# A change to a kernel

A Trainium2 kernel in raw Bass. Each change is traced through the code before it is run; then its result is given, and at the end why.

## The inputs

From the reference program:

~~~python
D_MODEL = 1024
BATCH = 1
SEQ = 1024
DEPTH = 1
N_ATT_HEADS = 8
ATT_HEAD_DIM = 128
KV_LORA = 256
IDX_HEADS = 8
IDX_DIM = 64
TOPK_MAX = 256
Q_BLOCK = 128
N_RET_HEADS = 4
RET_QK_DIM = 128
RET_V_DIM = 256
RET_CHUNK = 128
N_GROUPS = 4
EXPERTS_PER_GROUP = 4
N_EXPERTS = N_GROUPS * EXPERTS_PER_GROUP
EXPERT_FF = 256
TOP_K_EXPERTS = 2
EPS = 1e-6
ATT_Q_W = N_ATT_HEADS * ATT_HEAD_DIM
RET_QK_W = N_RET_HEADS * RET_QK_DIM
RET_V_W = N_RET_HEADS * RET_V_DIM
SPLITS = (ATT_Q_W, KV_LORA, IDX_HEADS * IDX_DIM, IDX_DIM, IDX_HEADS,
          RET_QK_W, RET_QK_W, RET_V_W, RET_V_W, D_MODEL, D_MODEL)
IN_WIDTH = sum(SPLITS)
kernel_name = "hybrid_dsa_retention_hmoe_block"
_drawn_inputs = setup_inputs
def setup_inputs(seed: int = 0) -> dict:
    key = jax.random.key(seed)
    ks = jax.random.split(key, 24)
    L = DEPTH
    f32 = jnp.float32
    def nrm(k, shape, fan_in):
        return jax.random.normal(k, shape, f32) * (fan_in ** -0.5)
    def gain(k, shape):
        return 1.0 + 0.02 * jax.random.normal(k, shape, f32)
    return {
        "x": jax.random.normal(ks[0], (BATCH, SEQ, D_MODEL), f32),
        "norm1_g": gain(ks[1], (L, D_MODEL)),
        "w_in": nrm(ks[2], (L, D_MODEL, IN_WIDTH), D_MODEL),
        "kv_norm_g": gain(ks[3], (L, KV_LORA)),
        "w_kv_up": nrm(ks[4], (L, KV_LORA, 2 * ATT_HEAD_DIM), KV_LORA),
        "q_norm_g": gain(ks[5], (L, ATT_HEAD_DIM)),
        "k_norm_g": gain(ks[6], (L, ATT_HEAD_DIM)),
        "idx_k_norm_g": gain(ks[7], (L, IDX_DIM)),
        "ret_norm_g": gain(ks[8], (L, N_RET_HEADS, RET_V_DIM)),
        "w_att_branch": nrm(ks[9], (L, ATT_Q_W, D_MODEL), ATT_Q_W),
        "w_ret_branch": nrm(ks[10], (L, RET_V_W, D_MODEL), RET_V_W),
        "w_out": nrm(ks[11], (L, D_MODEL, D_MODEL), D_MODEL),
        "norm2_g": gain(ks[12], (L, D_MODEL)),
        "w_group_router": nrm(ks[13], (L, D_MODEL, N_GROUPS), D_MODEL),
        "b_group_router": 0.01 * jax.random.normal(ks[14], (L, N_GROUPS), f32),
        "w_expert_router": nrm(ks[15], (L, D_MODEL, N_EXPERTS), D_MODEL),
        "b_expert_router": 0.01 * jax.random.normal(ks[16], (L, N_EXPERTS), f32),
        "w_exp_gate": nrm(ks[17], (L, N_EXPERTS, D_MODEL, EXPERT_FF), D_MODEL),
        "w_exp_up": nrm(ks[18], (L, N_EXPERTS, D_MODEL, EXPERT_FF), D_MODEL),
        "w_exp_down": nrm(ks[19], (L, N_EXPERTS, EXPERT_FF, D_MODEL), EXPERT_FF),
    }
def setup_inputs(seed=0):
    import zlib
    import numpy as np
    out = dict(_drawn_inputs(seed))
    spreads = {}
    factors = {'kv_norm_g': 4.135,
     'q_norm_g': 4.737,
     'k_norm_g': 7.95,
     'ret_norm_g': 21.436,
     'b_group_router': 15.638,
     'b_expert_router': 45.068,
     'norm2_g': 6.763}
    for name, (base, spread) in spreads.items():
        noise = np.random.default_rng([zlib.crc32(name.encode()), seed]).standard_normal(out[name].shape)
        drawn = base * np.exp(spread * noise) if base else spread * noise
        out[name] = __import__('jax').numpy.asarray(drawn.astype(out[name].dtype))
    for name, factor in factors.items():
        out[name] = (out[name] * factor).astype(out[name].dtype)
    return out
~~~

## The kernel

This version passes the check below. Parts that the changes do not touch are left out, as marked.

~~~python
from contextlib import ExitStack
import numpy as np
import concourse.bass as bass
from concourse import mybir
ALU = mybir.AluOpType
ACT = mybir.ActivationFunctionType
F32 = mybir.dt.float32
F32R = mybir.dt.float32r
I32 = mybir.dt.int32
U32 = mybir.dt.uint32
X = mybir.AxisListType.X
P = 128
S = 1024
D = 1024
NT = S // P
KT = D // P
HA, DH = 8, 128
# ... lines 18 to 21 left out
NG, EPG, NE, FF = 4, 4, 16, 256
# ... lines 23 to 48 left out
K_TI = K_P4 + NG
NTILE = S * 2 // P + NE - 1
NX = 4
K_SI = K_TI + 32
K_TOK = K_SI + HA
K_IO = K_TOK + 2 * NT
K_SEL = K_IO + P
K_END = K_SEL + NG + NE
# ... lines 57 to 59 left out
def constants():
# ... lines 61 to 78 left out
    c[:, K_TOK:K_TOK + 2 * NT] = np.tile(np.arange(NT) * float(P), 2)[None, :] + p + 1
# ... lines 80 to 87 left out
        self.at = {}
    def use(self, name, bank, n=1):
        before = sorted({self.released[b] for b in range(bank, bank + n)} - {None})
# ... lines 91 to 93 left out
        self.at[name] = (bank, self.count[bank], before)
# ... lines 95 to 99 left out
    def wait_full(self, eng, name):
        eng.wait_ge(self.full[self.at[name][0]], self.at[name][1])
# ... lines 102 to 118 left out
class Step:
    def __init__(self, n):
        self.n, self.half, self.parity = n, n // 2, n % 2
# ... lines 122 to 125 left out
    def reached(self, n):
        return self.n >= n
# ... lines 128 to 130 left out
def program(nc, w, scratch, out):
    ctx = ExitStack()
    with ctx:
        def sem(name):
            return ctx.enter_context(nc.semaphore(name))
        base = (nc.sbuf_base + 63) // 64 * 64
        place = [base]
        def sb(name, shape, dt=F32, at=None):
            n = 4 * int(np.prod(shape[1:]))
            off = place[0] if at is None else at
            if at is None:
                place[0] += (n + 31) // 32 * 32
            assert off + n <= nc.sbuf_usable_end, (name, off + n, nc.sbuf_usable_end)
            return nc.alloc_sbuf_tensor_at(name, shape, dt, offset=off)
        cst = sb("cst", [P, K_END])
        gains = sb("gains", [P, 64])
        small = sb("small", [P, 512])
        owner = sb("owner", [P, 32], I32)
        fresh = sb("fresh", [P, 32], I32)
        token = sb("token", [P, 32], U32)
# ... lines 151 to 153 left out
        nt_at = place[0]
# ... lines 155 to 165 left out
        w_up = sb("w_up", [P, 2, 2 * DH])
# ... lines 167 to 171 left out
        ps = ctx.enter_context(nc.psum_tensor("ps", [P, 8 * BANK], F32))
# ... lines 173 to 186 left out
        rqT = [r1t(f"rqT{i}", [P, S], i * S) for i in range(2)]
        rkT = r1t("rkT", [P, S], 2048)
# ... lines 189 to 194 left out
        rT = r1t("rT", [P, S], 17408)
# ... lines 196 to 198 left out
        qst0 = [r1t(f"qst0_{t}", [P, BANK], at) for t, at in
                enumerate([i * BANK for i in range(2)] + [3072 + i * BANK for i in range(4)] + [7168 + i * BANK for i in range(2)])]
        qst1 = [None, None] + [r1t(f"qst1_{i}", [P, BANK], at) for i, at in
                               enumerate((6144, 3072, 3072 + BANK, 9216, 9216 + BANK, 9216 + 2 * BANK))]
        q_sq = [r1t(f"q_sq{i}", [P, 4, DH], 7168 + i * BANK) for i in range(2)]
        qrow = [r1t(f"qrow{i}", [P, HA, DH], i * D) for i in range(2)]
        qT_hi = [r1t(f"qT_hi{i}", [P, HA, P], 2048 + i * D, F32R) for i in range(2)]
        qT_lo = [[sb(f"qT_lo{2 * i + g}", [P, 4, P], F32R, at=at) for g, at in enumerate(pair)] for i, pair in enumerate(
            [(wr_at + 4 * BANK * (NR - 1), wr_at + 4 * BANK * (NR + NH - 1)),
             (wr_at + 4 * BANK * (NR + 2 * NH - 1), r1 + 4 * 18432)])]
        prob = [r1t(f"prob{i}", [P, S], 4096 + i * S) for i in range(4)]
        pT = r1t("pT", [P, NT, 2, 4 * P], 8192)
        aT = [r1t(f"aT{i}", [P, HA, P], 16384 + i * D) for i in range(2)]
        sig = [r1t(f"sig{i}", [P, 4, S], i * 4096) for i in range(4)]
        a_raw = [sb(f"a_raw{i}", [P, S], at=v_at + i * 4096) for i in range(2)]
        a_hi = [sb(f"a_hi{i}", [P, S], F32R, at=dist_at + i * 4096) for i in range(2)]
        a_lo = [sb(f"a_lo{i}", [P, S], F32R, at=dist_at + 8192 + i * 4096) for i in range(2)]
        w_raw += [sb(f"w_raw{NR + i}", [P, BANK], at=v_at + i * 4 * BANK) for i in range(NE_RAW)]
        s2_kept = [r1t(f"s2_{i}", [P, BANK], 16384 + i * BANK) if i < 5 else sb(f"s2_{i}", [P, BANK], at=up_at + (i - 5) * 4 * BANK)
                   for i in range(8)]
        f_sum = [sb(f"f_sum{i}", [P, 4, BANK], at=dist_at + i * 16 * BANK) for i in range(2)]
        h_sb = r1t("h_sb", [P, NT, D], 0)
        xres = r1t("xres", [P, NT, D], 8192)
        g2b = r1t("g2b", [P, D], 16384)
        w_rt = r1t("w_rt", [P, KT, 32], 17408)
# ... lines 224 to 235 stand in the diff
        p_lo = sb("p_lo", [P, 2 * NT], F32R, at=r1 + 4 * 18896)
        hot = sb("hot", [P, 2 * NT, P], F32R, at=dist_at + 4 * (16 * NT * NE + (NT + 1) * NE))
        W3 = 3 * 4 * BANK
        e_raw = [sb(f"e_raw{i}", [P, W3], at=nt_at + i * 4 * W3) for i in range(2)]
        e_x = [sb(f"e_x{i}", [P, D], at=nt_at + 8 * W3 + i * 4 * D if i < 2 else wr_at + 16 * W3 + 16 * D + 16 * FF + (i - 2) * 4 * D)
               for i in range(NX)]
        e_y = [sb(f"e_y{i}", [P, D], at=nt_at + 8 * W3 + 8 * D + i * 4 * D) for i in range(2)]
# ... lines 243 to 245 left out
        x_hi = [sb(f"x_hi{i}", [P, KT, P], F32R, at=e_at + i * 4 * D) for i in range(2)]
        x_lo = [sb(f"x_lo{i}", [P, KT, P], F32R, at=e_at + (2 + i) * 4 * D) for i in range(2)]
        gated = sb("gated", [P, FF], at=e_at + 16 * D)
        arow = sb("arow", [P, FF], at=e_at + 16 * D + 4 * FF)
        at_hi = sb("at_hi", [P, 2, P], F32R, at=e_at + 16 * D + 8 * FF)
        at_lo = sb("at_lo", [P, 2, P], F32R, at=e_at + 16 * D + 12 * FF)
        ident = cst[:, K_ID:K_ID + P]
# ... lines 253 to 278 left out
        xres_in, h_stored = [sem(f"xres_in{t}") for t in range(NT)], sem("h_stored")
        rt_in, h_half_sq, h_sq, h_rstd, n2_done, n2_stored = (sem(n) for n in ("rt_in", "h_half_sq", "h_sq", "h_rstd", "n2_done", "n2_stored"))
        h_gained = [sem(f"h_gained{c}") for c in range(2)]
        g_shift, g_exp, e_shift, e_exp = (sem(n) for n in ("g_shift", "g_exp", "e_shift", "e_exp"))
        chosen, ranked, owner_done = sem("chosen"), sem("ranked"), sem("owner_done")
        hot_done, token_done, fresh_done = sem("hot_done"), sem("token_done"), sem("fresh_done")
        ew_in = [[sem(f"ew_in{i}{j}") for j in range(3)] for i in range(2)]
        ex_in = [sem(f"ex_in{i}") for i in range(NX)]
        ehi_done, elo_done = [sem(f"ehi_done{j}") for j in range(3)], [sem(f"elo_done{j}") for j in range(3)]
# ... lines 288 to 292 left out
        dest_done, p_done2 = sem("dest_done"), sem("p_done2")
        def cols(src, c0, n, at=0):
# ... lines 295 to 313 left out
        for g, src in (("ba", w["w_att"]), ("br", w["w_ret"])):
# ... lines 315 to 317 left out
        number = {name: i for i, (name, _, _) in enumerate(blocks)}
# ... lines 319 to 361 left out
        bk = Banks(full, free)
# ... lines 363 to 365 left out
        for half in range(2):
# ... lines 367 to 373 left out
        for half in range(2):
# ... lines 375 to 448 left out
        def bank(name, n=BANK):
            c = bk.col(name)
            return ps[:, c:c + n]
        def used(c):
            if isinstance(used_at[c], int):
                return chunk_used, used_at[c]
            b, n, _ = bk.at[used_at[c]]
            return full[b], n
# ... lines 457 to 465 left out
        def _(sp):
            def load_chunk(c):
                for slot_at, piece, _, before in raws[c]:
                    if before >= 0:
                        sp.wait_ge(lo_ready, before + 1)
                    for src, row, c0, n, at in piece:
                        sp.dma_start(w_raw[slot_at][:, at:at + n],
                                     src[row * P:(row + 1) * P, c0:c0 + n]).then_inc(w_in[slot_at], 16)
            for t in range(NT):
                sp.dma_start(xin[:, t, :], w["x"][t * P:(t + 1) * P, :]).then_inc(x_in[t], 16)
                if t == 3:
                    sp.dma_start(cst[:], w["cst"]).then_inc(const_in, 16)
                    sp.dma_start(gains[:, 0:NGAIN], w["gains"]).then_inc(const_in, 16)
            for j in range(2):
                sp.dma_start(w_up[:, j, :], w["w_kv_up"][j * P:(j + 1) * P, :]).then_inc(up_in, 16)
# ... lines 481 to 506 left out
            for c in range(first, number["ba0"] * KT):
                load_chunk(c)
            sp.wait_ge(ret_stored, 48 * HR)
            for n, (name, k) in enumerate(act_chunks):
                load_chunk(number["ba0"] * KT + n)
                if n >= 2:
                    sp.wait_ge(a_lo_ready, n - 1)
                else:
                    sp.wait_ge(lo_ready, (number["m7"] + 1) * KT)
                src = att_dram if name[:2] == "ba" else ret_dram
                sp.dma_start(a_raw[n % 2][:], src[k * P:(k + 1) * P, :]).then_inc(a_in[n % 2], 16)
            sp.dma_start(g2b[:], w["norm2_g"].partition_broadcast(P)).then_inc(rt_in, 16)
            sp.dma_start(w_rt[:], w["w_rt"].rearrange("(k p) n -> p k n", p=P)).then_inc(rt_in, 16)
            sp.dma_start(b_rt[:], w["b_rt"].partition_broadcast(P)).then_inc(rt_in, 16)
            for c in range(number["wo0"] * KT, len(chunks)):
                load_chunk(c)
                k = c - number["wo0"] * KT
                if k == 4:
                    sp.wait_ge(mix_lo, 16)
# ... lines 526 to 537 stand in the diff
            sp.wait_ge(owner_done, 1)
            def load_expert(i):
# ... lines 540 to 560 stand in the diff
        @block.tensor
        def _(pe):
            mm, tr = nc.tensor.matmul, nc.tensor.transpose
            def three(out, a, b, first, last, skip=False):
                mm(out, a[0], b[0], start=first, stop=False, skip_group_check=skip)
                mm(out, a[0], b[1], start=False, stop=False, skip_group_check=skip)
                return mm(out, a[1], b[0], start=False, stop=last, skip_group_check=skip)
            def product(name):
                i = number[name]
# ... lines 570 to 572 left out
                for k in range(KT):
# ... lines 574 to 577 left out
                    for f in range(4):
# ... lines 579 to 581 left out
                        fs, ts = slice(f * P, (f + 1) * P), slice(q[1] * BANK, (q[1] + 1) * BANK)
# ... lines 583 to 589 left out
            def gemm(name):
# ... lines 591 to 593 left out
                i = number[name]
# ... lines 595 to 671 left out
            for t in range(2, NT):
# ... lines 673 to 675 left out
                for h in range(HI):
# ... lines 677 to 680 left out
                    for k0 in range(0, nk, BANK):
                        n = min(BANK, nk - k0)
                        qs, ks = slice(t * P, (t + 1) * P), slice(k0, k0 + n)
# ... lines 684 to 746 left out
            for m in range(STEPS + LAG + 4):
# ... lines 748 to 770 left out
                if pv_at(m):
                    t, g, part = pv_at(m)
# ... lines 773 to 856 left out
            for n in range(2 * NT):
                if n % 4 == 0:
                    pe.wait_ge(hot_done, n // 4 + 1)
# ... lines 860 to 862 left out
            def slot_weights():
                name = ("p_slot",)
                pe.wait_ge(p_done2, 1)
                pe.wait_ge(ranked, 1)
                for n in range(2 * NT):
                    last = mm(bank(name, 64), hot[:, n, :], tile_p[:, n].rearrange("p a i -> p (a i)"),
                              start=n == 0, stop=n == 2 * NT - 1)
                bk.filled(last, name)
            def turn_rows(i):
                pe.wait_ge(ex_in[i.n % NX], 16 * (i.n // NX + 1))
                if i.reached(1):
                    pe.wait_ge(exT_lo, i.n)
                for k in range(KT):
                    last = tr(ps[:, B_XT + k * P:B_XT + (k + 1) * P], e_x[i.n % NX][:].rearrange("s (p k) -> s k p", k=KT)[:, k, :], ident)
                last.then_inc(exT_full, 1)
            def gate_up(i):
                b = i.parity
                pe.wait_ge(exT_lo, i.n + 1)
                if i.reached(1):
                    pe.wait_ge(gu_read, i.n)
                for k in range(KT):
                    if k % 4 == 0:
                        pe.wait_ge(elo_done[k // 4], i.n + 1)
                    wk = [e[b][:, k // 4 * 2048:(k // 4 + 1) * 2048].rearrange("p (a k f) -> p k a f", a=2, f=FF)[:, k % 4]
                          for e in (e_hi, e_lo)]
                    last = three(ps[:, B_GU:B_GU + 2 * FF].rearrange("p (a f) -> p a f", a=2),
                                 (x_hi[b][:, k, :], x_lo[b][:, k, :]), wk, k == 0, k == KT - 1)
                last.then_inc(gu_full, 1)
            def turn_act(i):
                pe.wait_ge(gu_read, i.n + 1)
                if i.reached(1):
                    pe.wait_ge(eaT_lo, i.n)
                for k in range(2):
                    last = tr(ps[:, B_AT + k * P:B_AT + (k + 1) * P], arow[:].rearrange("s (p k) -> s k p", k=2)[:, k, :], ident)
                last.then_inc(eaT_full, 1)
            def down(i):
                b = i.parity
                pe.wait_ge(eaT_lo, i.n + 1)
                pe.wait_ge(elo_done[2], i.n + 1)
                if i.reached(1):
                    pe.wait_ge(ey_read, i.n)
                for n in range(2):
                    for k in range(2):
                        ws = slice(4096 + k * D + n * BANK, 4096 + k * D + (n + 1) * BANK)
# ... lines 907 to 914 stand in the diff
                if not (i + 1).reached(NTILE):
                    turn_rows(i + 1)
                if not i.reached(NTILE):
                    gate_up(i)
                if i.reached(1):
                    down(i - 1)
            each_step(work, NTILE)
        @block.scalar
        def _(act):
            seq = Seq(act, s_act)
            A = nc.scalar.activation
            def hi(c):
# ... lines 927 to 933 left out
                if c >= NH:
                    act.wait_ge(*used(c - NH))
# ... lines 936 to 1095 left out
            def out_turn(h):
                for j in range(2):
# ... lines 1098 to 1107 left out
                    rows = ret_dram[(2 * h + j) * P:(2 * h + j + 1) * P, :]
                    if j:
                        for half in range(2):
                            act.dma_start(rows[:, half * BANK:(half + 1) * BANK], dst[half]).then_inc(ret_stored, 16)
                    else:
                        act.dma_start(rows, rT[:]).then_inc(ret_stored, 16)
# ... lines 1114 to 1161 left out
            def a_part(n):
# ... lines 1163 to 1165 left out
                if n >= 2:
                    c = number["ba0"] * KT + n - 2
                    act.wait_ge(*used(c))
# ... lines 1169 to 1171 left out
            def turned_sum(n, k):
                q, at = ((0, 1), (0, 0), (1, 0), (0, 1))[n], f_sum[(1, 0, 0, 1)[n]]
                act.wait_ge(t_built, 4 * (0, 0, 1, 2)[n] + k + 1)
                if n:
                    act.wait_ge(*used(m1 + 8 * n - 1))
# ... lines 1177 to 1236 left out
            for k in range(KT):
                hi(number["wo1a"] * KT + k + NH - 1)
# ... lines 1239 to 1244 left out
            for k in range(KT):
                hi(number["wo1b"] * KT + k + NH - 1)
# ... lines 1247 to 1262 left out
            keep_logits(1)
            for t in range(4, NT):
                norm2(t)
            act.wait_ge(g_shift, 1)
            A(rs[:, 15, 64:64 + NT * NG], rs[:, 15, 64:64 + NT * NG], ACT.Exp).then_inc(g_exp, 1)
            act.wait_ge(e_shift, 1)
# ... lines 1269 to 1275 stand in the diff
                nc.scalar.copy(e_hi[b][:, ws], e_raw[b][:, ws]).then_inc(ehi_done[j], 1)
            def x_part(i):
                act.wait_ge(exT_full, i.n + 1)
                if i.reached(2):
                    act.wait_ge(gu_full, i.n - 1)
                nc.scalar.copy(x_hi[i.parity][:].rearrange("p k q -> p (k q)"), ps[:, B_XT:B_XT + D]).then_inc(exT_hi, 1)
            def rows_out(i):
                act.wait_ge(ey_full, i.n + 1)
                if i.reached(2):
                    act.wait_ge(ey_out[i.parity], 16 * i.half)
                n = tile_at(i)
                A(e_y[i.parity][:], ps[:, B_Y:B_Y + D], ACT.Identity, scale=p_slot[:, n:n + 1]).then_inc(ey_read, 1)
            for j in range(2):
                w_part(Step(0), j)
            act.wait_ge(n2_stored, 16 * NT)
            act.wait_ge(h_stored, 16 * (NT + 1))
            x_part(Step(0))
            def a_part(i):
                act.wait_ge(eaT_full, i.n + 1)
                if i.reached(1):
                    act.wait_ge(ey_full, i.n)
                nc.scalar.copy(at_hi[:].rearrange("p k q -> p (k q)"), ps[:, B_AT:B_AT + FF]).then_inc(eaT_hi, 1)
            act.wait_ge(slot_done, 1)
            def work(i):
                if i.reached(2):
                    rows_out(i - 2)
                if i.reached(1):
                    a_part(i - 1)
                if not (i + 1).reached(NTILE):
# ... lines 1305 to 1308 left out
                if i.reached(1):
                    act.wait_ge(gu_read, i.n)
                A(gated[:], ps[:, B_GU:B_GU + FF], ACT.Silu).then_inc(gu_silu, 1)
# ... lines 1312 to 1317 left out
        def _(dve):
# ... lines 1319 to 1340 left out
            V.tensor_reduce(small[:, 24:32], sq[:, :, KVL:KVL + DI], X, ALU.add).then_inc(kv_sq, 1)
# ... lines 1342 to 1345 left out
            V.tensor_tensor(kvrows[:, :, 0:KVL], kvrows[:, :, 0:KVL], small[:, 32:40].unsqueeze(2).to_broadcast([P, NT, KVL]), ALU.mult).then_inc(ckv_n, 1)
# ... lines 1347 to 1400 left out
            def out_q1():
                for t in range(NT):
                    bk.wait_read(dve, ("q1", t))
                    src = qrow[t][:, 4:8] if t < 2 else qst1[t][:].rearrange("p (h d) -> p h d", d=DH)
                    seq(V.tensor_tensor(q_sq[t % 2][:], src, src, ALU.mult))
                    V.tensor_reduce(small[:, S_QR + HA * t + 4:S_QR + HA * (t + 1)], q_sq[t % 2][:], X, ALU.add).then_inc(q_squares, 1)
# ... lines 1407 to 1411 left out
            for t in range(NT):
                nk = (t + 1) * P
                sc = dist[:, tile_off(t):tile_off(t) + nk]
                if nk <= TOPK:
                    seq(V.tensor_scalar(sc, cst[:, K_REL:K_REL + nk], float(-t * P), None, ALU.add))
                    V.tensor_tensor(sc[:, t * P:], sc[:, t * P:], cst[:, K_CAUS:K_CAUS + P], ALU.add).then_inc(dist_done, 1)
# ... lines 1418 to 1427 left out
                V.scalar_tensor_tensor(sc, cst[:, K_REL:K_REL + nk], float(-t * P), sc, ALU.add, ALU.add).then_inc(dist_done, 1)
# ... lines 1429 to 1464 left out
            def a_part(n):
# ... lines 1466 to 1468 left out
                V.tensor_tensor(a_lo[n % 2][:], a_raw[n % 2][:], a_hi[n % 2][:].bitcast(F32), ALU.subtract).then_inc(a_lo_ready, 1)
# ... lines 1470 to 1546 left out
            def mix(m):
# ... lines 1548 to 1551 left out
                if m >= 1:
# ... lines 1553 to 1555 left out
                    V.tensor_tensor(n_lo[:, f, hs], sig[2 + f // 4][:, f % 4, hs], n_hi[:, f, hs].bitcast(F32),
                                    ALU.subtract).then_inc(mix_lo, 1)
# ... lines 1558 to 1597 left out
            seq(V.memset(ones[:], 1.0))
            seq(V.tensor_scalar(pad_row[:], cst[:, K_REL:K_REL + 1], -1.0, float(S + 1), ALU.mult, ALU.add))
# ... lines 1600 to 1602 left out
            bk.read(V.tensor_tensor(lgt[:], bank(name, NT * (NG + NE)).rearrange("p (t e) -> p t e", e=NG + NE),
                                    small[:, 288:296].unsqueeze(2).to_broadcast([P, NT, NG + NE]), ALU.mult), name)
            bk.wait_read(dve, name)
            seq(V.tensor_tensor(lgt[:, :, 0:NG], lgt[:, :, 0:NG], b_rt[:, 0:NG].unsqueeze(1).to_broadcast([P, NT, NG]), ALU.add))
            def r(i, n=NT * NE):
                return rs[:, i, 0:n]
            def r3(i, n=NE):
                return rs[:, i, 0:NT * n].rearrange("p (t e) -> p t e", e=n)
            def wide(a, n=NE):
                return a.unsqueeze(2).to_broadcast([P, NT, n])
            gl, el = lgt[:, :, 0:NG], r3(1)
            g_prob = rs[:, 15, 64:64 + NT * NG].rearrange("p (t g) -> p t g", g=NG)
            def first_of_max(dst, src, top, pri, n):
                seq(V.tensor_reduce(top, src, X, ALU.max))
                seq(V.tensor_tensor(dst, src, wide(top, n), ALU.is_equal))
                seq(V.tensor_tensor(dst, dst, cst[:, pri:pri + n].unsqueeze(1).to_broadcast([P, NT, n]), ALU.mult))
                seq(V.tensor_reduce(r(15, NT), dst, X, ALU.max))
                seq(V.tensor_tensor(dst, dst, wide(r(15, NT), n), ALU.is_equal))
            first_of_max(r3(0, NG), gl, r(9, NT), K_P4, NG)
            V.tensor_tensor(g_prob, gl, wide(r(9, NT), NG), ALU.subtract).then_inc(g_shift, 1)
            seq(V.tensor_tensor(el, lgt[:, :, NG:], b_rt[:, NG:].unsqueeze(1).to_broadcast([P, NT, NE]), ALU.add))
            seq(V.tensor_scalar(r(2, NT * NG), r(0, NT * NG), 1.0, BIG, ALU.subtract, ALU.mult))
            groups = [r(i).rearrange("p (q e) -> p q e", e=EPG) for i in (1, 3)]
            seq(V.tensor_tensor(groups[1], groups[0], r(2, NT * NG).unsqueeze(2).to_broadcast([P, NT * NG, EPG]), ALU.add))
            first_of_max(r3(4), r3(3), r(10, NT), K_P16, NE)
            seq(V.scalar_tensor_tensor(r(5), r(4), -3 * BIG, r(3), ALU.mult, ALU.add))
            first_of_max(r3(6), r3(5), r(11, NT), K_P16, NE)
            V.tensor_tensor(r(8, NT), r(11, NT), r(10, NT), ALU.subtract).then_inc(e_shift, 1)
            picks = [pre[:, n, 4 * NE:12 * NE] for n in range(3)]
            def shifted(n, d):
                return pre[:, n, (4 - d) * NE:(12 - d) * NE]
            seq(V.tensor_tensor(picks[0], r(4), r(6), ALU.add))
# ... lines 1635 to 1640 stand in the diff
            seq(V.tensor_tensor(rs[:, 0, 0:NE * NT].rearrange("p (e m) -> p e m", m=NT),
                                small[:, 320:336].unsqueeze(2).to_broadcast([P, NE, NT]),
                                cst[:, K_THR:K_THR + NE * NT].rearrange("p (e m) -> p e m", m=NT), ALU.is_gt))
            seq(V.tensor_reduce(small[:, 336:352], rs[:, 0, 0:NE * NT].rearrange("p (e m) -> p e m", m=NT), X, ALU.add))
            two = rs[:, 0:2, :].rearrange("p a n -> p (a n)").rearrange("p (e f) -> p e f", f=NE)
# ... lines 1646 to 1705 stand in the diff
                seq(V.tensor_copy(p_slot, bank(name, 32)))
                V.tensor_tensor(p_slot, p_slot, bank(name, 64)[:, 32:], ALU.add).then_inc(slot_done, 1)
            def w_part(i, j):
                b = i.parity
                dve.wait_ge(ehi_done[j], i.n + 1)
                ws = slice(j * 2048, (j + 1) * 2048)
                V.tensor_tensor(e_lo[b][:, ws], e_raw[b][:, ws], e_hi[b][:, ws].bitcast(F32), ALU.subtract).then_inc(elo_done[j], 1)
            def x_part(i):
                dve.wait_ge(exT_hi, i.n + 1)
                V.tensor_tensor(x_lo[i.parity][:].rearrange("p k q -> p (k q)"), ps[:, B_XT:B_XT + D],
                                x_hi[i.parity][:].rearrange("p k q -> p (k q)").bitcast(F32), ALU.subtract).then_inc(exT_lo, 1)
            def a_part2(i):
                dve.wait_ge(eaT_hi, i.n + 1)
                V.tensor_tensor(at_lo[:].rearrange("p k q -> p (k q)"), ps[:, B_AT:B_AT + FF],
                                at_hi[:].rearrange("p k q -> p (k q)").bitcast(F32), ALU.subtract).then_inc(eaT_lo, 1)
# ... lines 1721 to 1729 stand in the diff
                if not (i + 1).reached(NTILE):
                    x_part(i + 1)
                    w_part(i + 1, 0)
                dve.wait_ge(gu_silu, i.n + 1)
                if i.reached(1):
                    dve.wait_ge(eaT_full, i.n)
                V.tensor_tensor(arow[:], gated[:], ps[:, B_GU + FF:B_GU + 2 * FF], ALU.mult).then_inc(gu_read, 1)
                if not (i + 1).reached(NTILE):
# ... lines 1738 to 1742 left out
        def _(pool):
# ... lines 1744 to 1747 left out
            def rstd(dst, src, n, width, last=None):
                seq(G.tensor_scalar(dst, src, 1.0 / width, EPS, ALU.mult, ALU.add))
                inst = G.tensor_tensor(dst, dst, nhalf.to_broadcast([P, n]), ALU.pow)
# ... lines 1751 to 1754 left out
            def lo(c):
# ... lines 1756 to 1759 left out
                G.tensor_tensor(w_lo[c % NH][:, :width], split_from(c)[:, :width], w_hi[c % NH][:, :width].bitcast(F32),
                                ALU.subtract).then_inc(lo_ready, 1)
            def ahead(name):
                for k in range(KT):
                    lo(number[name] * KT + k + NH - 1)
# ... lines 1765 to 1856 left out
            def rstd2(g):
                gs = slice(4 * g, 4 * g + 4)
# ... lines 1859 to 1861 left out
                rstd(small[:, 288:296][:, gs], small[:, 288:296][:, gs], 4, D, (h_rstd, 1))
            for b in blocks[10:number["wo1b"]]:
                ahead(b[0])
            for k in range(KT):
                lo(number["wo1b"] * KT + k + NH - 1)
# ... lines 1867 to 1869 left out
            def add_rows(i):
                pool.wait_ge(ey_read, i.n + 1)
                if i.reached(1):
                    pool.wait_ge(ey_out[(i - 1).parity], 16 * ((i - 1).half + 1))
                n = tile_at(i)
                G.indirect_dma_start(out=out, out_offset=bass.IndirectOffsetOnAxis(ap=dest[:, n:n + 1], axis=0),
                                     in_=e_y[i.parity][:], in_offset=None, compute_op=ALU.add).then_inc(ey_out[i.parity], 16)
            def gather_rows(i):
                if i.reached(NTILE):
                    return
                if i.reached(NX):
                    pool.wait_ge(exT_full, i.n - NX + 1)
# ... lines 1882 to 1893 stand in the diff
                    add_rows(i - 2)
            each_step(work, NTILE)
            add_rows(Step(NTILE - 1))
            for i in range(2):
                pool.wait_ge(ey_out[i], 16 * ((NTILE + 1 - i) // 2))
            for j in range(3):
                pool.wait_ge(elo_done[j], NTILE)
def kernel(**inputs):
# ... lines 1902 to 1905 left out
    shapes = {
        "x": ("x", (S, D)), "w_in": ("w_in", (D, C_GR + D)),
        "w_kv_up": ("w_kv_up", (KVL, 2 * DH)), "w_att": ("w_att_branch", (D, D)), "w_ret": ("w_ret_branch", (D, D)), "w_out": ("w_out", (D, D)),
        "norm2_g": ("norm2_g", (D,)),
        "w_gate": ("w_exp_gate", (NE * D, FF)), "w_up": ("w_exp_up", (NE * D, FF)), "w_down": ("w_exp_down", (NE * FF, D)),
    }
    for name, (src, shape) in shapes.items():
        arrays[f"in_{name}"] = np.ascontiguousarray(inputs[src]).reshape(shape)
    arrays["in_w_rt"] = np.concatenate([np.asarray(inputs["w_group_router"]).reshape(D, NG),
                                        np.asarray(inputs["w_expert_router"]).reshape(D, NE),
                                        np.zeros((D, 32 - NG - NE), np.float32)], axis=1)
# ... lines 1917 to 1925 left out
    out = nc.dram_tensor("out", (S + P, D), F32, kind="ExternalOutput").ap()
    scratch = {n: nc.dram_tensor(f"{n}_dram", (S, D), F32, kind=SCRATCH).ap() for n in ("q", "att", "ret", "n2")}
    program(nc, w, scratch, out)
    r = run(nc, [arrays], core_ids=[0])
    return r.results[0]["out"][:S].reshape(1, S, D)
SCRATCH = "Internal"
~~~

## The check

Each version is built for the chip and then run in the instruction-level simulator with its race detector on. The run must end, and the outputs must be finite and agree with the reference within bounds. A version can fail by a data race, a semaphore race, a deadlock, NaN or inf, wrong values, a read of memory that it has not written, or a refusal by the build. The simulator fills memory that was never written with NaN and refuses most reads of bytes that still belong to an earlier tile.

## Change 1, to the kernel above

~~~diff
--- before.py
+++ after.py
@@ -224,12 +224,12 @@
         b_rt = r1t("b_rt", [P, NG + NE], 17664)
         lgt = r1t("lgt", [P, NT, NG + NE], 17688)
         h_junk = [r1t(f"h_junk{i}", [P, BANK], 17856 + i * BANK) for i in range(2)]
-        lgT = sb("lgT", [P, S], at=nt_at)
+        lgT = sb("lgT", [P, S], at=nt_at + 32 * S)
         hT = sb("hT", [P, NT, D], at=dist_at)
         rs = sb("rs", [P, 16, NT * NE], at=dist_at)
-        pre = sb("pre", [P, 3, 12 * NE], at=nt_at + 4 * S)
-        o_pre = sb("o_pre", [P, (NT + 1) * NE], at=nt_at + 4 * S + 4 * 36 * NE)
-        ones = sb("ones", [P, P], at=nt_at + 4 * S + 4 * 45 * NE)
+        pre = sb("pre", [P, 3, 12 * NE], at=nt_at + 36 * S)
+        o_pre = sb("o_pre", [P, (NT + 1) * NE], at=nt_at + 36 * S + 4 * 36 * NE)
+        ones = sb("ones", [P, P], at=nt_at + 36 * S + 4 * 45 * NE)
         tile_tok = sb("tile_tok", [P, 2 * NT, 32], F32R, at=dist_at + 4 * 4 * NT * NE)
         tile_p = sb("tile_p", [P, 2 * NT, 2, 32], F32R, at=r1 + 4 * 17856)
         p_hi = sb("p_hi", [P, 2 * NT], F32R, at=r1 + 4 * 18880)
@@ -526,12 +526,28 @@
                 if 4 <= k < 8:
                     for t in range(2 * k - 8, 2 * k - 6):
                         sp.dma_start(xres[:, t, :], w["x"][t * P:(t + 1) * P, :]).then_inc(xres_in[t], 16)
+            def load_weights(b, j, e, **new):
+                if j == 2:
+                    rows = w["w_down"][bass.ds(e * FF, FF), :].rearrange("(p k) n -> p (k n)", p=P)
+                    sp.dma_start(e_raw[b][:, 4096:], rows, **new).then_inc(ew_in[b][2], 16)
+                    return
+                for at, src in ((0, w["w_gate"]), (FF, w["w_up"])):
+                    rows = src[bass.ds(e * D, D), :].rearrange("(p k) f -> p (k f)", p=P)[:, j * 1024:(j + 1) * 1024]
+                    sp.dma_start(e_raw[b][:, j * 2048 + at * 4:j * 2048 + at * 4 + 1024], rows, **new).then_inc(ew_in[b][j], 16)
+            def load_first(j):
+                sp.wait_ge(*used(number["wo1b"] * KT + 2 * j + 1))
+                load_weights(0, j, 0)
             for g in range(2):
                 for t in range(4 * g, 4 * g + 4):
                     bk.wait_read(sp, (out_half(t), t))
                     sp.dma_start(out[t * P:(t + 1) * P, :], h_sb[:, t, :]).then_inc(h_stored, 16)
                     if t == 0:
                         sp.dma_start(out[S:S + P, :], h_sb[:, t, :]).then_inc(h_stored, 16)
+                if g == 0:
+                    load_first(0)
+                    load_first(1)
+                else:
+                    load_first(2)
                 for t in range(4 * g, 4 * g + 4):
                     sp.wait_ge(n2_done, t + 1)
                     sp.dma_start(n2_dram[t * P:(t + 1) * P, :], xres[:, t, :]).then_inc(n2_stored, 16)
@@ -540,21 +556,17 @@
                 n = tile_at(i)
                 e = sp.value_load(owner[0:1, n:n + 1], min_val=0, max_val=NE - 1)
                 b = i.parity
+                if i.n == 1:
+                    sp.wait_ge(ex_in[0], 16)
                 if i.n == 2:
                     sp.wait_ge(fresh_done, 1)
-                new = {"cond": sp.value_load(fresh[0:1, n:n + 1], min_val=0, max_val=1)} if i.reached(2) else {}
-                for j in range(2):
+                new = {"cond": sp.value_load(fresh[0:1, n:n + 1], min_val=0, max_val=1)} if i.n != 1 else {}
+                for j in range(3):
+                    if i.n == 0:
+                        sp.wait_ge(ew_in[0][j], (32, 32, 16)[j])
                     if i.reached(2):
                         sp.wait_ge(elo_done[j], i.n - 1)
-                    for at, src in ((0, w["w_gate"]), (FF, w["w_up"])):
-                        rows = src[bass.ds(e * D, D), :].rearrange("(p k) f -> p (k f)", p=P)[:, j * 1024:(j + 1) * 1024]
-                        sp.dma_start(e_raw[b][:, j * 2048 + at * 4:j * 2048 + at * 4 + 1024], rows, **new).then_inc(ew_in[b][j], 16)
-                    if not i.reached(2) and i.n == 1 and j == 0:
-                        sp.wait_ge(ex_in[0], 16)
-                if i.reached(2):
-                    sp.wait_ge(elo_done[2], i.n - 1)
-                rows = w["w_down"][bass.ds(e * FF, FF), :].rearrange("(p k) n -> p (k n)", p=P)
-                sp.dma_start(e_raw[b][:, 4096:], rows, **new).then_inc(ew_in[b][2], 16)
+                    load_weights(b, j, e, **new)
             each_step(load_expert, NTILE - 1)
             for i in range(2):
                 sp.wait_ge(ey_out[i], 16 * ((NTILE + 1 - i) // 2))
@@ -907,8 +919,8 @@
                         last = three(ps[:, B_Y + n * BANK:B_Y + (n + 1) * BANK], (at_hi[:, k, :], at_lo[:, k, :]),
                                      (e_hi[b][:, ws], e_lo[b][:, ws]), k == 0, k == 1)
                 last.then_inc(ey_full, 1)
+            slot_weights()
             turn_rows(Step(0))
-            slot_weights()
             def work(i):
                 if i.reached(1):
                     turn_act(i - 1)
@@ -1269,7 +1281,7 @@
             A(rs[:, 8, 0:NT], rs[:, 8, 0:NT], ACT.Exp).then_inc(e_exp, 1)
             def w_part(i, j):
                 b = i.parity
-                act.wait_ge(ew_in[b][j], (32, 32, 16)[j] * (i.half + 1))
+                act.wait_ge(ew_in[b][j], (32, 32, 16)[j] * (i.half + (1 if b else 2)))
                 if i.reached(2):
                     act.wait_ge(ey_full if j == 2 else gu_full, i.n - 1)
                 ws = slice(j * 2048, (j + 1) * 2048)
@@ -1635,6 +1647,15 @@
             seq(V.tensor_tensor(picks[1], picks[0], shifted(0, 1), ALU.add))
             seq(V.tensor_tensor(picks[2], picks[1], shifted(1, 2), ALU.add))
             V.tensor_tensor(o_pre[:, NE:], picks[2], shifted(2, 4), ALU.add).then_inc(chosen, 1)
+            dve.wait_ge(g_exp, 1)
+            seq(V.tensor_reduce(r(12, NT), g_prob, X, ALU.add))
+            seq(V.reciprocal(r(12, NT), r(12, NT)))
+            dve.wait_ge(e_exp, 1)
+            seq(V.tensor_scalar(r(13, NT), r(8, NT), 1.0, None, ALU.add))
+            seq(V.reciprocal(r(13, NT), r(13, NT)))
+            p1, p2 = small[:, 304:312], small[:, 312:320]
+            seq(V.tensor_tensor(p1, r(12, NT), r(13, NT), ALU.mult))
+            seq(V.tensor_tensor(p2, p1, r(8, NT), ALU.mult))
             bk.wait_full(dve, ("rank",))
             c = bk.col(("rank",))
             seq(V.tensor_copy(small[:, 320:336], ps[:, c + NT * NE:c + (NT + 1) * NE]))
@@ -1646,60 +1667,48 @@
             seq(V.tensor_tensor(two, cst[:, K_EXC:K_EXC + NE * NE].rearrange("p (e f) -> p e f", f=NE),
                                 small[:, 336:352].unsqueeze(1).to_broadcast([P, NE, NE]), ALU.mult))
             seq(V.tensor_reduce(small[:, 352:368], two, X, ALU.add))
+            V.scalar_tensor_tensor(r3(5), small[:, 352:368].unsqueeze(1).to_broadcast([P, NT, NE]), float(P),
+                                   ps[:, c:c + NT * NE].rearrange("p (t e) -> p t e", e=NE), ALU.mult, ALU.add).then_inc(ranked, 1)
+            dve.wait_ge(ranked, 1)
+            picked = rs[:, 4:8:2, 0:NT * NE]
+            seq(V.tensor_tensor(picked, picked, r(5).unsqueeze(1).to_broadcast([P, 2, NT * NE]), ALU.mult))
+            seq(V.tensor_reduce(small[:, 416:432].rearrange("p (j t) -> p j t", j=2), picked.rearrange("p j (t e) -> p j t e", e=NE), X, ALU.add))
+            NS = 2 * NT
+            tile_hot = rs[:, 8:12, :].rearrange("p a n -> p (a n)").rearrange("p (s i) -> p s i", i=32)
+            seq(V.tensor_scalar(r(14, NS), small[:, 416:432], 1.0 / P, 0.5 / P - 0.5, ALU.mult, ALU.add))
+            seq(V.tensor_scalar(r(14, NS), r(14, NS), float(3 << 22), None, ALU.add))
+            seq(V.tensor_scalar(r(14, NS), r(14, NS), float(3 << 22), None, ALU.subtract))
+            seq(V.scalar_tensor_tensor(r(2, NS), r(14, NS), -float(P), small[:, 416:432], ALU.mult, ALU.add))
+            seq(V.tensor_tensor(tile_hot, cst[:, K_TI:K_TI + 32].unsqueeze(1).to_broadcast([P, NS, 32]),
+                                r(14, NS).unsqueeze(2).to_broadcast([P, NS, 32]), ALU.is_equal))
+            seq(V.tensor_tensor(tile_tok[:], tile_hot, cst[:, K_TOK:K_TOK + NS].unsqueeze(2).to_broadcast([P, NS, 32]), ALU.mult))
+            for q in range(4):
+                qs = slice(4 * q, 4 * q + 4)
+                V.tensor_tensor(hot[:, qs], r(2, NS)[:, qs].unsqueeze(2).to_broadcast([P, 4, P]),
+                                cst[:, K_IO:K_IO + P].unsqueeze(1).to_broadcast([P, 4, P]), ALU.is_equal).then_inc(hot_done, 1)
             seq(V.tensor_tensor(small[:, 368:384], small[:, 352:368], small[:, 336:352], ALU.add))
             four = rs[:, 0:4, :].rearrange("p a n -> p (a n)").rearrange("p (i e) -> p i e", e=NE)
             seq(V.tensor_tensor(four, small[:, 368:384].unsqueeze(1).to_broadcast([P, 32, NE]),
                                 cst[:, K_TI:K_TI + 32].unsqueeze(2).to_broadcast([P, 32, NE]), ALU.is_le))
             seq(V.tensor_reduce(small[:, 384:416], four, X, ALU.add))
+            seq(V.tensor_scalar(fresh[:, 0:1], small[:, 384:385], 1.0, None, ALU.min))
             V.tensor_scalar(owner[:], small[:, 384:416], float(NE - 1), None, ALU.min).then_inc(owner_done, 1)
-            seq(V.tensor_scalar(small[:, 352:368], small[:, 352:368], float(P), None, ALU.mult))
-            V.tensor_tensor(r3(5), ps[:, c:c + NT * NE].rearrange("p (t e) -> p t e", e=NE),
-                            small[:, 352:368].unsqueeze(1).to_broadcast([P, NT, NE]), ALU.add).then_inc(ranked, 1)
-            dve.wait_ge(ranked, 1)
-            for j, oh in ((0, 4), (1, 6)):
-                seq(V.tensor_tensor(r(oh), r(oh), r(5), ALU.mult))
-                seq(V.tensor_reduce(small[:, 416 + 8 * j:424 + 8 * j], r3(oh), X, ALU.add))
-            NS = 2 * NT
-            tile_hot = rs[:, 4:8, :].rearrange("p a n -> p (a n)").rearrange("p (s i) -> p s i", i=32)
-            seq(V.tensor_scalar(r(14, NS), small[:, 416:432], 1.0 / P, 0.5 / P - 0.5, ALU.mult, ALU.add))
-            seq(V.tensor_scalar(r(14, NS), r(14, NS), float(3 << 22), None, ALU.add))
-            seq(V.tensor_scalar(r(14, NS), r(14, NS), float(3 << 22), None, ALU.subtract))
-            seq(V.scalar_tensor_tensor(r(10, NS), r(14, NS), -float(P), small[:, 416:432], ALU.mult, ALU.add))
-            seq(V.tensor_tensor(tile_hot, cst[:, K_TI:K_TI + 32].unsqueeze(1).to_broadcast([P, NS, 32]),
-                                r(14, NS).unsqueeze(2).to_broadcast([P, NS, 32]), ALU.is_equal))
-            seq(V.tensor_tensor(tile_tok[:], tile_hot, cst[:, K_TOK:K_TOK + NS].unsqueeze(2).to_broadcast([P, NS, 32]), ALU.mult))
-            for q in range(4):
-                qs = slice(4 * q, 4 * q + 4)
-                V.tensor_tensor(hot[:, qs], r(10, NS)[:, qs].unsqueeze(2).to_broadcast([P, 4, P]),
-                                cst[:, K_IO:K_IO + P].unsqueeze(1).to_broadcast([P, 4, P]), ALU.is_equal).then_inc(hot_done, 1)
+            bk.wait_full(dve, ("token",))
+            V.tensor_scalar(token[:], bank(("token",), 32), -1.0, 0.0, ALU.add, ALU.max).then_inc(token_done, 1)
+            both = small[:, 304:320]
+            seq(V.tensor_copy(p_hi[:], both))
+            seq(V.tensor_tensor(p_lo[:], both, p_hi[:].bitcast(F32), ALU.subtract))
+            for j, part in enumerate((p_hi, p_lo)):
+                inst = V.tensor_tensor(tile_p[:, :, j, :], tile_hot, part[:].bitcast(F32).unsqueeze(2).to_broadcast([P, NS, 32]), ALU.mult)
+            inst.then_inc(p_done2, 1)
             seq(V.tensor_tensor(small[:, 465:488], small[:, 385:408], small[:, 384:407], ALU.not_equal))
             seq(V.tensor_scalar(small[:, 488:495], small[:, 408:415], float(NE), None, ALU.is_lt))
             seq(V.tensor_tensor(small[:, 481:488], small[:, 481:488], small[:, 488:495], ALU.max))
             V.tensor_copy(fresh[:, 1:31], small[:, 465:495]).then_inc(fresh_done, 1)
-            bk.wait_full(dve, ("token",))
-            V.tensor_scalar(token[:], bank(("token",), 32), -1.0, 0.0, ALU.add, ALU.max).then_inc(token_done, 1)
             bk.read(V.tensor_copy(small[:, 384:416], bank(("token",), 32)), ("token",))
             bk.wait_read(dve, ("token",))
             seq(V.tensor_scalar(small[:, 464:496], small[:, 384:416], 0.0, pad_row[:], ALU.is_equal, ALU.mult))
             V.scalar_tensor_tensor(dest[:], small[:, 464:496], -1.0, small[:, 384:416], ALU.add, ALU.add).then_inc(dest_done, 1)
-            dve.wait_ge(g_exp, 1)
-            seq(V.tensor_reduce(r(12, NT), g_prob, X, ALU.add))
-            seq(V.reciprocal(r(12, NT), r(12, NT)))
-            dve.wait_ge(e_exp, 1)
-            seq(V.tensor_scalar(r(13, NT), r(8, NT), 1.0, None, ALU.add))
-            seq(V.reciprocal(r(13, NT), r(13, NT)))
-            p1, p2 = small[:, 304:312], small[:, 312:320]
-            seq(V.tensor_tensor(p1, r(12, NT), r(13, NT), ALU.mult))
-            seq(V.tensor_tensor(p2, p1, r(8, NT), ALU.mult))
-            both = small[:, 304:320]
-            seq(V.tensor_copy(p_hi[:], both))
-            seq(V.tensor_tensor(p_lo[:], both, p_hi[:].bitcast(F32), ALU.subtract))
-            spot = rs[:, 8:12, :].rearrange("p a n -> p (a n)").rearrange("p (s i) -> p s i", i=32)
-            seq(V.tensor_tensor(spot, cst[:, K_TI:K_TI + 32].unsqueeze(1).to_broadcast([P, NS, 32]),
-                                r(14, NS).unsqueeze(2).to_broadcast([P, NS, 32]), ALU.is_equal))
-            for j, part in enumerate((p_hi, p_lo)):
-                inst = V.tensor_tensor(tile_p[:, :, j, :], spot, part[:].bitcast(F32).unsqueeze(2).to_broadcast([P, NS, 32]), ALU.mult)
-            inst.then_inc(p_done2, 1)
             def slot_weights():
                 name = ("p_slot",)
                 bk.wait_full(dve, name)
@@ -1721,9 +1730,9 @@
             dve.wait_ge(n2_stored, 16 * NT)
             dve.wait_ge(h_stored, 16 * (NT + 1))
             w_part(Step(0), 0)
+            slot_weights()
             x_part(Step(0))
             w_part(Step(0), 1)
-            slot_weights()
             def work(i):
                 if i.reached(1):
                     a_part2(i - 1)
@@ -1882,12 +1891,12 @@
                 n = tile_at(i)
                 G.indirect_dma_start(out=e_x[i.n % NX][:], out_offset=None, in_=n2_dram,
                                      in_offset=bass.IndirectOffsetOnAxis(ap=token[:, n:n + 1], axis=0)).then_inc(ex_in[i.n % NX], 16)
+            pool.wait_ge(n2_stored, 16 * NT)
             pool.wait_ge(token_done, 1)
-            pool.wait_ge(dest_done, 1)
-            pool.wait_ge(n2_stored, 16 * NT)
-            pool.wait_ge(h_stored, 16 * (NT + 1))
             for i in range(NX):
                 gather_rows(Step(i))
+            pool.wait_ge(h_stored, 16 * (NT + 1))
+            pool.wait_ge(dest_done, 1)
             def work(i):
                 gather_rows(i + NX)
                 if i.reached(2):
~~~

### Trace

1. Hunks in order.
- `lgT`, `pre`, `o_pre`, `ones` move up by 32*S bytes from `nt_at`.
- SP gains `load_weights` and `load_first`, filling `e_raw[0]` with expert 0 early and incrementing `ew_in[0][j]`.
- `load_expert` makes step 0 conditional on `fresh[0]` and moves the `ex_in[0]` wait.
- PE swaps `slot_weights` and `turn_rows(Step(0))`.
- ACT raises the `ew_in[0]` thresholds by one round.
- DVE moves the probabilities earlier, reorders owner, hot and token work, changes rows of `rs`, and writes `fresh[:, 0:1]`.
- DVE calls `slot_weights` before `x_part`.
- Pool gathers before its `h_stored` and `dest_done` waits.

2. Bytes at `nt_at`. W3 = 6144, so `e_raw[0]` is 0..24576, `e_raw[1]` is 24576..49152, `e_x[0..1]` is 49152..57344 and `e_y` ends at 65536. `lgT` is now 32768..36864, `pre` 36864..39168, `o_pre` ..39744, `ones` ..40256. All lie outside `e_raw[0]` and inside `e_raw[1]`, in its j=1 part (32768..40960).

3. Can the step 1 load into `e_raw[1]` overtake readers of these four? SP now runs `sp.wait_ge(ex_in[0], 16)` before every load of step 1. That needs gather 0, hence `token_done`, hence DVE past the rank result made from `o_pre` and past the logits made from `lgT`. The `pre` reads on DVE precede `chosen`. Ordered.

4. Can `load_first` overwrite live bytes? The declarations at `nt_at` are left out. `mix` reads `n_hi` and writes `n_lo`, indexed [:, f, S], and two such tensors fill the 65536 bytes used here. Each f-slice is 4096 bytes, so part j of `e_raw[0]` (8192 bytes) is slices 2j and 2j+1. The wait is `used(number["wo1b"] * KT + 2 * j + 1)`: chunks 1, 3, 5. If `n_hi` comes first, each wait covers exactly the slices overwritten, and the new `lgT` takes `n_lo` slice 0, consumed in the same chunk as `n_hi` slice 0. The printed sizes fit this layout; the declaration is not visible.

5. Can SP block itself? All weight chunks are issued before these waits. For g=0 it waits for chunks 1 and 3, for g=1 chunk 5, after the h halves of that group. Nothing printed makes `wo1b` wait for `n2_stored`. No cycle.

6. `ew_in[0]` counts. `load_first` gives 32, 32, 16. Step 0 waits for those full values before issuing, so two rounds never share the semaphore in flight; the Trainium skill's DMA page warns that in-flight DMAs sharing one can meet a wait early. A second round gives 64, 64, 32. ACT at step 0 waits (half 0 + 2) rounds: 64, 64, 32. At step 2 SP first waits `elo_done[j]` >= 1, then issues; ACT waits 96, 96, 48. At step 1 and 3 `b` is 1: one and two rounds. A skipped conditional DMA must still increment; the kept `cond` loads from step 2 on already count by rounds. Counts agree to step 30 (half 15: 17 rounds, the early one plus 16 even steps).

7. Is `fresh[0]` right and written? `seq(V.tensor_scalar(fresh[:, 0:1], small[:, 384:385], 1.0, None, ALU.min))` precedes `owner_done`; SP reads after `sp.wait_ge(owner_done, 1)`. Owner 0 gives 0 and keeps expert 0; any other gives 1 and reloads. The later copy writes `fresh[:, 1:31]` only. `fresh_done` is still waited at step 2. Step 1 stays unconditional.

8. Rows of `rs` (512 bytes each). `tile_tok` sits at byte 2048, which is rows 4..7. `tile_hot` now uses rows 8..11. Its write destroys r(8), r(9), r(10), r(11); r(8) was last needed for p1 and p2, which now go to `small[:, 304:320]` before the rank wait. `picked = rs[:, 4:8:2]` is rows 4 and 6, multiplied by row 5 broadcast over two, as r(oh) was before. The reduce gives [P, 2, 8] in `small[:, 416:432]`, the same j-then-t order. `tile_tok` overwrites rows 4..7 only after that reduce.

9. Row 2. r(2, 16) feeds `hot`; afterwards `four` writes rows 0..3. A `seq` add stands between, and VectorE's queue is strict FIFO, so its completion follows the four `hot` reads. `tile_tok` rows are not written again while PE reads them. `tile_hot` survives until `tile_p`. Fine.

10. Does the unscaled `small[:, 352:368]` break anything? The `scalar_tensor_tensor` computes starts*128 + ranks into r3(5), with one PSUM input, legal on VectorE. `small[:, 368:384]` wants the unscaled starts, which it now finds. `small[:, 384:416]` is read for `fresh` before the token copy overwrites it, and `small[:, 465:495]` is copied to `fresh` before `dest` reuses it.

11. Early probabilities: DVE waits `g_exp` and `e_exp`; ACT makes these from `g_shift` and `e_shift`, already posted. `tile_p` lies over `h_junk`, whose squares precede the rstd used in `lgt`. No loop, no live overlap.

12. PSUM: the token bank is read by the token scalar op, then again by `bk.read(V.tensor_copy(...), ("token",))`. `p_done2` now comes between these reads, and PE `slot_weights` waits only for `p_done2` and `ranked`. Would p_slot, or the following B_XT transposes, share the token bank? Then a PE write could meet that copy. Before, both reads preceded `p_done2` and the gather. Bank numbers are in left-out lines. Old order showed p_slot distinct from B_XT and B_GU; for token nothing is shown. This stays open.

13. PE and DVE swap. DVE: `w_part(0,0)`, slot read, `x_part`. PE: slot, then turn, then `gate_up(0)`. ACT waits `exT_full`, then `slot_done`. Each side meets the other in order; no deadlock.

14. Pool. Gathers need `n2_stored` and `token_done`. `e_x[0..1]` cover nt slices finished before the last norm2. `e_x[2]` starts at wr_at+118784; touching `h_sb` (first 32768 bytes of r1) would need r1 more than 86016 bytes above wr_at, and with 65536 for nt and 75648 for r1 that passes the roughly 208 KiB the Trainium skill's SBUF page gives. So dropping `h_stored` before gathers is harmless. `add_rows` still follows `h_stored` and `dest_done`, so accumulation into `out` follows its stores.

15. Weighing: counts, rows and address moves close. The riskiest new access is the early write to `e_raw[0]`, closed by the `used(...)` wait under the layout of step 4. The residual danger is the token bank of step 12, a possible PSUM race. A pass is forecast.

Verdict before the run: it passes the check (chance of passing: 73 in 100).

### Result

The version passed the check.

## Why change 1 passed

A near version read memory that it had not written, or went out of bounds:

~~~text
RuntimeError: Attempt to read data for sbuf tensor rs_173 (id: 130) accessed memory that's potentially conflicting with
  - tile_tok_177 (line 144, 
~~~

From that version to this one:

~~~diff
--- before.py
+++ after.py
@@ -1675,9 +1675,9 @@
             seq(V.tensor_reduce(small[:, 416:432].rearrange("p (j t) -> p j t", j=2), picked.rearrange("p j (t e) -> p j t e", e=NE), X, ALU.add))
             NS = 2 * NT
-            tile_hot = rs[:, 4:8, :].rearrange("p a n -> p (a n)").rearrange("p (s i) -> p s i", i=32)
+            tile_hot = rs[:, 8:12, :].rearrange("p a n -> p (a n)").rearrange("p (s i) -> p s i", i=32)
             seq(V.tensor_scalar(r(14, NS), small[:, 416:432], 1.0 / P, 0.5 / P - 0.5, ALU.mult, ALU.add))
             seq(V.tensor_scalar(r(14, NS), r(14, NS), float(3 << 22), None, ALU.add))
             seq(V.tensor_scalar(r(14, NS), r(14, NS), float(3 << 22), None, ALU.subtract))
-            seq(V.scalar_tensor_tensor(r(10, NS), r(14, NS), -float(P), small[:, 416:432], ALU.mult, ALU.add))
+            seq(V.scalar_tensor_tensor(r(2, NS), r(14, NS), -float(P), small[:, 416:432], ALU.mult, ALU.add))
             seq(V.tensor_tensor(tile_hot, cst[:, K_TI:K_TI + 32].unsqueeze(1).to_broadcast([P, NS, 32]),
                                 r(14, NS).unsqueeze(2).to_broadcast([P, NS, 32]), ALU.is_equal))
@@ -1685,5 +1685,5 @@
             for q in range(4):
                 qs = slice(4 * q, 4 * q + 4)
-                V.tensor_tensor(hot[:, qs], r(10, NS)[:, qs].unsqueeze(2).to_broadcast([P, 4, P]),
+                V.tensor_tensor(hot[:, qs], r(2, NS)[:, qs].unsqueeze(2).to_broadcast([P, 4, P]),
                                 cst[:, K_IO:K_IO + P].unsqueeze(1).to_broadcast([P, 4, P]), ALU.is_equal).then_inc(hot_done, 1)
             seq(V.tensor_tensor(small[:, 368:384], small[:, 352:368], small[:, 336:352], ALU.add))
~~~

The riskiest edit keeps one one-hot for two uses. `tile_tok` starts at `dist_at + 4 * 4 * NT * NE`, which is byte 2048. It holds 16 * 32 * 4 = 2048 bytes, so it covers exactly rows 4 to 7 of `rs` (512 bytes each).

In the old kernel `tile_hot` sat on those rows and died when `tile_tok` was written over it. The weights then rebuilt the one-hot as `spot` in rows 8 to 11. That rebuild is removed, and `tile_p` now reads `tile_hot` after `tile_tok` is written.

The line that keeps this right is `tile_hot = rs[:, 8:12, :]`. The companion edit moves the slot offset from `r(10, NS)` to `r(2, NS)`, because row 10 now lies inside `tile_hot`; row 2 is rewritten by `four` only after the `hot` builds.

The near version kept `rs[:, 4:8, :]`. Its message names a read of `rs` that conflicts with `tile_tok`. The reader is likely the `tile_p` multiply by `tile_hot`, the one later read of those rows. The deciding rule comes from the check's statement and the message: most reads of bytes that another tensor has since written are refused, this one included. On a chip the near version would probably multiply token values into the weights (not run).

The trace in hindsight. The forecast was right. Steps 8 and 9 decided it: `tile_tok` on rows 4 to 7, `tile_hot` on rows 8 to 11, row 2 rewritten only after the `hot` builds, "`tile_hot` survives until `tile_p`". The address sums and the 17 rounds at step 30 recount correctly.

Step 4 rests on the left-out `n_hi` and `n_lo` declarations. Step 14 rests on a guess that the `nt_at` region lies outside the gap between `wr_at` and `r1`; its size bound needs that. Step 6 assumes that a skipped conditional DMA still increments.

The pass settles step 12's open token-bank doubt and the doubts of steps 4 and 14 for the simulated run only; the chip was not run.

To carry over. When a change drops a recomputed buffer and reuses the first copy, compute the byte ranges of every alias written between that copy's creation and its new last read, and check what else lived in the rows it moves to.
